# A change to a kernel

A Trainium2 kernel in Tile. Each change is traced through the code before it is run; then its result is given, and at the end why.

## The inputs

From the reference program:

~~~python
D_MODEL = 1024
BATCH = 1
SEQ = 512
DEPTH = 1
HEAD_DIM = 64
N_HEADS_A = 4
N_HEADS_C = 4
N_HEADS_D = 4
CONV_CH = 4 * HEAD_DIM
CONV_K = 3
MIX_WIDTH = (N_HEADS_A + N_HEADS_C + N_HEADS_D) * HEAD_DIM + CONV_CH
N_GROUPS = MIX_WIDTH // HEAD_DIM
BLOCK = 128
CMP_LEN = 32
CMP_STRIDE = 16
CMP_HIDDEN = 256
SEL_BLOCK = 64
N_SELECT = 16
NSA_WINDOW = 512
N_NSA_BRANCH = 3
DILATED_CONFIGS = ((128, 1), (512, 4), (2048, 16))
D_FF = -(-(8 * D_MODEL) // (3 * 256)) * 256
A_COLS = N_HEADS_A * HEAD_DIM + 6 * HEAD_DIM + N_NSA_BRANCH * N_HEADS_A
IN_COLS = A_COLS + 3 * CONV_CH + 3 * N_HEADS_C * HEAD_DIM + 3 * N_HEADS_D * HEAD_DIM
NEG_INF = -1e30
FORCE_SCORE = 1e6
RMS_EPS = 1e-6
D_SSM = 512
SSM_GROUP = 16
N_SSM_GROUPS = D_SSM // SSM_GROUP
SSM_STATE = 64
D_ATTN = D_MODEL - D_SSM
N_Q_HEADS = D_ATTN // HEAD_DIM
N_KV_HEADS = 2
Q_PER_KV = N_Q_HEADS // N_KV_HEADS
KV_DIM = N_KV_HEADS * HEAD_DIM
D_IN = D_SSM + D_ATTN + 2 * KV_DIM
WINDOW = 128
N_BUCKETS = 32
def setup_inputs(seed=0):
    out = dict(first_inputs(seed))
    for name, value in second_inputs(seed + 1).items():
        if name != "x":
            out[name + "_2"] = value
    return out
def setup_inputs(seed=0):
    import zlib
    import numpy as np
    out = dict(_drawn_inputs(seed))
    spreads = {}
    factors = {'b_gate': 2.833,
     'g_q_nsa': 8.0,
     'g_k_cmp': 8.0,
     'g_k_slc': 8.0,
     'g_k_win': 8.0,
     'pe_k_cmp': 6.826,
     'g_q_dil': 8.0,
     'g_k_dil': 7.6,
     'g_out': 3.765,
     'g_ffn': 5.037,
     'b_mod_2': 2.922,
     'norm1_w_2': 6.017,
     'lam_re_2': 64.0,
     'lam_im_2': 46.488,
     'log_dt_2': 55.248,
     'ssm_b_re_2': 64.0,
     'ssm_b_im_2': 64.0,
     'ssm_c_re_2': 64.0,
     'ssm_c_im_2': 59.232,
     'b_glu_2': 64.0,
     'q_norm_w_2': 8.0,
     'k_norm_w_2': 8.0,
     'sinks_2': 188.538,
     'out_norm_ssm_2': 63.76,
     'out_norm_attn_2': 63.328,
     'norm2_w_2': 16.169,
     'conv_b_2': 30.72,
     'rel_bias_2': 8.0}
    for name, (base, spread) in spreads.items():
        noise = np.random.default_rng([zlib.crc32(name.encode()), seed]).standard_normal(out[name].shape)
        drawn = base * np.exp(spread * noise) if base else spread * noise
        out[name] = jnp.asarray(drawn.astype(out[name].dtype))
    for name, factor in factors.items():
        out[name] = (out[name] * factor).astype(out[name].dtype)
    return out
~~~

## The kernel

This version passes the check below. Parts that the changes do not touch are left out, as marked.

~~~python
import numpy as np
from contextlib import ExitStack
import concourse.bass as bass
import concourse.tile as tile
from concourse import mybir
F32 = mybir.dt.float32
F32R = mybir.dt.float32r
AF = mybir.ActivationFunctionType
ALU = mybir.AluOpType
AX = mybir.AxisListType
PSUM = bass.MemoryType.PSUM
DRAM = bass.MemoryType.DRAM
P = 128
S = 512
D = 1024
KD = D // P
NT = S // P
# ... lines 18 to 23 left out
SL_A = [2.0 ** -k for k in (1, 3, 5, 7)]
# ... lines 25 to 28 left out
MORE = 1
NPOS = 2
# ... lines 31 to 43 stand in the diff
          kwa=(512, 576), vwa=(576, 640), gta=(640, 652), cvb=(652, 908), cvc=(908, 1164),
          cvu=(1164, 1420), qc=(1420, 1676), kc=(1676, 1932), vc=(1932, 2188),
          qd=(2188, 2444), kd=(2444, 2700), vd=(2700, 2956))
W1_CHUNKS = [
    ("cmp", _rng(_C["kca"], _C["vca"])),
    ("kv", _rng(_C["ksa"], _C["kwa"], _C["vsa"], _C["vwa"], _C["gta"])),
# ... lines 50 to 54 left out
W5_CHUNKS = [
    ("u0", np.arange(0, 256)), ("u1", np.arange(256, 512)),
    ("kv", np.arange(1024, 1280)), ("q0", np.arange(512, 768)), ("q1", np.arange(768, 1024)),
# ... lines 58 to 124 left out
    mult = ((dist <= 128) * 1 + (dist % 4 == 0) * 1 + (dist % 16 == 0) * 1) * (dist >= 0)
# ... lines 126 to 149 left out
def arrays_of(i):
# ... lines 151 to 153 left out
    for name, items in w_plan().items():
        src = {k: g(k)[0] for k in {it[0] for it in items}}
# ... lines 156 to 176 left out
def build(tc, I, out, PV, PVN, CS, CSN, CS1, CSN1):
# ... lines 178 to 180 left out
    V = nc.vector
    G = nc.gpsimd
    def mm(o, l, r, start, stop, **k):
        nc.tensor.matmul(o, lhsT=l, rhs=r, start=start, stop=stop, **k)
    cpool = st.enter_context(tc.tile_pool(name="cpool", bufs=1))
    wpool = st.enter_context(tc.tile_pool(name="wpool", bufs=2))
# ... lines 187 to 189 left out
    pacc = st.enter_context(tc.tile_pool(name="pacc", bufs=3, space=PSUM))
    psc = st.enter_context(tc.tile_pool(name="psc", bufs=2, space=PSUM))
    ptr = st.enter_context(tc.tile_pool(name="ptr", bufs=2, space=PSUM))
    ppv = st.enter_context(tc.tile_pool(name="ppv", bufs=1, space=PSUM))
    def acc():
        return pacc.tile([P, 512], F32, tag="acc", name="acc")
    def sc():
        return psc.tile([P, 512], F32, tag="sc", name="sc")
    def tr():
        return ptr.tile([P, 512], F32, tag="tr", name="tr")
    def dbg(name, ap):
        if DBG is not None:
            DBG(nc, name, ap)
# ... lines 203 to 206 left out
    def C(n):
        o, w = (CS1 if n in CS1 else CS)[n]
        return (cst1 if n in CS1 else cst)[:, o:o + w]
# ... lines 210 to 217 left out
    def tables(after=None):
# ... lines 219 to 231 left out
    WM = 1072
    def cut(name, j):
        o, nk, n = plan_off[name][j]
        src = I[name][o:o + P * nk * n].rearrange("(p k n) -> p k n", p=P, k=nk)
# ... lines 236 to 242 left out
        return [_Lazy(name, src, c) for c in cuts]
    class _Lazy:
        def __init__(self, name, src, cut):
            self.name, self.src, self.cut, self.parts = name, src, cut, None
        def get(self):
            n = queue.index(self)
            for p_ in queue[:max(n + 1, min(n + 1 + AHEAD, limit[0]))]:
# ... lines 250 to 252 left out
        def load(self):
            k0, k1, c0, c1 = self.cut
            kk_, n = k1 - k0, c1 - c0
            m = kk_ * n
# ... lines 257 to 271 stand in the diff
            for a in after:
                e.enter_context(tc.issue_after(a.ins))
            n = max(i for i, p_ in enumerate(queue) if p_.parts is not None)
            for p_ in queue[n + 1:n + 1 + MORE]:
                p_.load()
    def enqueue(*blocks):
        ps = [cut(*b) for b in blocks]
        for b, p_ in zip(blocks, ps):
            wpieces[b] = p_
        for q in zip(*ps):
            queue.extend(q)
# ... lines 283 to 297 left out
    def pieces(w, m):
        o = []
        for p_ in w:
            ka, kb, ca, cb_ = p_.cut
            if ca <= m * P < cb_:
                hi, lo = p_.get()
# ... lines 304 to 306 left out
    ALL = slice(0, S)
    HALVES = (slice(0, S // 2), slice(S // 2, S))
    def mm3(ps, piece, xx, first, last, cs=ALL):
        _, hi, lo = piece
# ... lines 311 to 313 left out
    def proj_f(ps, w, x, m, k0=0, cs=ALL):
        pc_ = pieces(w, m)
        for n, pc in enumerate(pc_):
            mm3(ps, pc, x[k0 + pc[0]], n == 0, n == len(pc_) - 1, cs)
    def proj_group(group, x, order, cs=ALL):
# ... lines 319 to 326 left out
        for ks in (early, late):
# ... lines 328 to 336 left out
    def proj_t(ps, w, x, t, n):
        c = slice(t * P, (t + 1) * P)
        nk = w[-1].cut[1]
        for p_ in w:
            ka, kb, _, _ = p_.cut
            hi, lo = p_.get()
            for k in range(ka, kb):
                mm(ps[:, :n], x[k][:, 0, c], hi[:, k - ka, :n], k == 0, False)
                mm(ps[:, :n], x[k][:, 0, c], lo[:, k - ka, :n], False, False)
                mm(ps[:, :n], x[k][:, 1, c], hi[:, k - ka, :n], False, k == nk - 1)
    def hl():
        return hlp.tile([P, 2, S], F32R, tag="hl", name="hl")
    def split_scaled(dst, src, scale_col):
        act(dst[:, 0], src, AF.Copy, scale=scale_col)
        V.scalar_tensor_tensor(dst[:, 1], src, scale_col, dst.bitcast(F32)[:, 0], op0=ALU.mult, op1=ALU.subtract)
# ... lines 352 to 357 stand in the diff
    def rsqrt_m2(pool, tag, r, ms):
# ... lines 359 to 361 left out
        V.scalar_tensor_tensor(a, ms, EPS, a, op0=ALU.add, op1=ALU.mult)
        V.scalar_tensor_tensor(r, a, -3.0, r, op0=ALU.add, op1=ALU.mult)
    def head_norm(pool, dst, src, nh, dup):
        sq = pool.tile([P, 256], F32, tag="nsq", bufs=2, name="nsq")
        v3 = sq[:, :nh * HD].rearrange("p (h d) -> p h d", h=nh)
        s3 = src.rearrange("p (h d) -> p h d", h=nh)
        V.tensor_tensor(v3, s3, s3, op=ALU.mult)
        ss = pool.tile([P, nh], F32, tag="nss", bufs=3, name="nss")
        V.tensor_reduce(ss, v3, axis=AX.X, op=ALU.add)
# ... lines 371 to 373 left out
        V.tensor_tensor(a, r, r, op=ALU.mult)
# ... lines 375 to 382 left out
    gcol = {}
    for n, (nm, f) in enumerate((("g_q_nsa", 1 / 1024), ("g_q_dil", 1 / 1024), ("q_norm_w_2", 1 / 1024), ("g_k_cmp", -1 / 128),
                                 ("g_k_slc", -1 / 128), ("g_k_win", -1 / 128), ("g_k_dil", -1 / 128),
                                 ("k_norm_w_2", -1 / 128))):
        V.tensor_scalar(gains[:, n:n + 1], V1(nm), f, None, op0=ALU.mult)
        gcol[nm] = gains[:, n:n + 1]
    for n, nm, w_ in ((8, "g_out", 8), (16, "out_ssm", 4), (20, "out_attn", 4)):
# ... lines 390 to 392 left out
    at = ExitStack()
    ap_ = at.enter_context(tc.tile_pool(name="attn1", bufs=1, reuse_waits="tile"))
# ... lines 395 to 420 left out
    V.tensor_tensor(r_t2, r_tok, r_tok, op=ALU.mult)
    V.scalar_tensor_tensor(r_t2, pr2[:, :NT], EPS, r_t2, op0=ALU.add, op1=ALU.mult)
    V.tensor_scalar(r_t2, r_t2, -0.5, 1.5, op0=ALU.mult, op1=ALU.add)
    V.tensor_tensor(r_tok, r_tok, r_t2, op=ALU.mult)
# ... lines 425 to 427 left out
            b = ap_.tile([P, S], F32, tag="btab", bufs=4, name="btab")
# ... lines 429 to 435 left out
    ps = acc()
    proj_f(ps, w, h, 0)
    kkv = ap_.tile([P, S], F32, tag="w", bufs=NW, name="kkv")
    V.scalar_tensor_tensor(kkv, ps, -0.5, r_bc, op0=ALU.mult, op1=ALU.mult)
    kk = ap_.tile([P, S], F32, tag="w", bufs=NW, name="kk")
    vv = ap_.tile([P, S], F32, tag="w", bufs=NW, name="vv")
# ... lines 442 to 446 left out
    nc.scalar.dma_start(w2c, I["w2c"])
# ... lines 448 to 455 stand in the diff
        proj_t(ps, w, h, t, 268)
        kt = ap_.tile([P, 256], F32, tag="tok", bufs=2, name="tok")
        act(kt[:, :128], ps[:, :128], AF.Copy, scale=r_tok[:, t:t + 1])
        act(vsw[:, t], ps[:, 128:256], AF.Copy, scale=r_tok[:, t:t + 1])
        V.scalar_tensor_tensor(gl[:, t], ps[:, 256:268], r_tok[:, t:t + 1], V1("b_gate"), op0=ALU.mult, op1=ALU.add)
        kn = ap_.tile([P, 2, 2, HD], F32, tag="tokn", bufs=2, name="tokn")
# ... lines 462 to 477 stand in the diff
            proj_t(ps, w, h, t, 256)
            qt = ap_.tile([P, 256], F32, tag="tok", bufs=2, name="tok")
            act(qt, ps[:, :256], AF.Copy, scale=r_tok[:, t:t + 1])
            qn = ap_.tile([P, 4, HD], F32, tag="tokn", bufs=2, name="tokn")
            head_norm(ap_, qn, qt, 4, 1)
            for a in range(2):
# ... lines 484 to 490 stand in the diff
        v = ap_.tile([P, NT, 256], F32, tag="vtok", bufs=2, name="vtok")
        for t in range(NT):
            ps = acc()
            proj_t(ps, w, h, t, 256)
            act(v[:, t], ps[:, :256], AF.Copy, scale=r_tok[:, t:t + 1])
        return v
    qaT = q_heads(2, "g_q_nsa", "qaT")
    pc = sc()
    for n, (src, pe) in enumerate(((kk, "pe_k"), (vv, "pe_v"))):
        kkm = ap_.tile([P, 16, 32], F32, tag="w", bufs=NW, name="kkm")
        V.memset(kkm[:, :, 31:32], 0.0)
        for half in range(2):
            V.tensor_tensor(kkm[:, 8 * half:8 * half + 8, 0:31],
                            src[:, 16 * half:16 * half + 496].rearrange("p (n a l) -> p a n l", n=31, l=2)[:, :, :, 0],
# ... lines 505 to 520 left out
    V.tensor_tensor(hu, hx, hx, op=ALU.mult)
    V.tensor_scalar(hu, hu, c1 * 0.044715, c1, op0=ALU.mult, op1=ALU.add)
    V.tensor_tensor(hu, hu, hx, op=ALU.mult)
    V.tensor_scalar(hu, hu, -2.0, 80.0, op0=ALU.mult, op1=ALU.min)
    act(hu, hu, AF.Exp)
    V.tensor_scalar(hu, hu, 1.0, None, op0=ALU.add)
# ... lines 527 to 530 left out
    pk = sc()
    for n in range(2):
        for m in range(2):
            mm(pk[:, n * HD:(n + 1) * HD], hgr[:, 2 * n + m].rearrange("p r n -> p (r n)"),
# ... lines 535 to 540 left out
    V.tensor_copy(kct, pk[:, 0:HD])
    kcn = ap_.tile([P, 1, 2, HD], F32, name="kcn")
# ... lines 543 to 565 stand in the diff
    V.tensor_tensor(yc, yc, mc.unsqueeze(2).to_broadcast([P, 16, 32]), op=ALU.subtract)
    act(yc.rearrange("p a n -> p (a n)"), yc.rearrange("p a n -> p (a n)"), AF.Exp, scale=-1.0)
    V.tensor_reduce(mc, yc, axis=AX.X, op=ALU.add)
# ... lines 569 to 571 left out
    V.tensor_tensor(yc, yc, mc.unsqueeze(2).to_broadcast([P, 16, 32]), op=ALU.mult)
    ptc = ap_.tile([P, S], F32, tag="w", bufs=NW, name="ptc")
    tp = tr()
# ... lines 575 to 585 stand in the diff
    mixed = [None] * 8
    osb = {}
    def finish_group(k):
        o = osb[k]
        sq = ap_.tile([P, S], F32, tag="w", bufs=NW, name="sq")
        act(sq, o, AF.Square)
        ps = sc()
        mm(ps, C("bd"), sq, True, True)
        rg = ap_.tile([P, S], F32, tag="w", bufs=NW, name="rg")
        rsqrt_m2(ap_, ("w", NW), rg, ps)
        V.scalar_tensor_tensor(o, o, gcol["g_out", k], rg, op0=ALU.mult, op1=ALU.mult)
        mixed[k] = hl()
        split(mixed[k], o)
    btA = bias_tabs(SL_A, None)
# ... lines 600 to 603 left out
    def nsa_tile(i, po):
        c0 = (i % 2) * P
        ml = ap_.tile([P, 8], F32, tag="ml", bufs=2, name="ml")
        sl = ap_.tile([P, 8], F32, tag="sl", bufs=2, name="sl")
        pr = []
# ... lines 609 to 615 stand in the diff
        V.tensor_tensor(sl.rearrange("p (b h) -> p b h", b=2), sl.rearrange("p (b h) -> p b h", b=2),
                        gate[:, i, :, 1:3].rearrange("p h b -> p b h"), op=ALU.mult)
        for c in range(8):
            V.tensor_scalar(pr[c][:, :W], pr[c][:, :W], sl[:, c:c + 1], None, op0=ALU.mult)
        for b in range(2):
            for j in range(i + 1):
                tp = tr()
                for q, hh in enumerate(HORD):
                    nc.tensor.transpose(tp[:, q * P:(q + 1) * P], pr[4 * b + hh][:, j * P:(j + 1) * P], ident)
                pt = ap_.tile([P, S], F32, tag="w", bufs=NW, name="pt")
                if (j + b) % 2:
                    act(pt, tp, AF.Copy)
                else:
                    V.tensor_copy(pt, tp)
                for half in range(2):
                    mm(po.rearrange("p (a c) -> p a c", a=2)[64 * half:64 * half + 64, :, c0:c0 + P],
                       vsw[:, j, 64 * b:64 * b + 64], pt[:, half * 256:half * 256 + 256].rearrange("p (a c) -> p a c", a=2),
                       False, b == 1 and j == i, skip_group_check=True)
    for ih in range(2):
        po = ppv.tile([P, 512], F32, tag="pv", name="po")
        for a in range(2):
            mm(po[:, a * 256:(a + 1) * 256], vblk[:, 2 * a:2 * a + 2].rearrange("p h d -> p (h d)"),
               ptc[:, ih * 256:(ih + 1) * 256], a == 0, False, skip_group_check=True)
        for i in (2 * ih, 2 * ih + 1):
            nsa_tile(i, po)
        for a in range(2):
# ... lines 642 to 672 stand in the diff
                act(a[:, c0:S], a[:, c0:S], AF.Ln, bias=one)
                sp = ap_.tile([P, S], F32, tag="w", bufs=NW, name="sbs")
# ... lines 675 to 684 stand in the diff
                                base=0, channel_multiplier=-1)
                atts[jt] = at_
            for jt in range(NT):
                mm(po[r0:r0 + 64, jt * P:S], vc[:, jt, hh * HD:(hh + 1) * HD], atts[jt][:, jt * P:S],
                   jt == 0, jt == NT - 1, skip_group_check=True)
        evac_o(4 + pair, po, slice(0, S))
    for k in (0, 1):
        finish_group(k)
# ... lines 693 to 699 stand in the diff
        c0 = (i % 2) * P
        ml = ap_.tile([P, 8], F32, tag="ml", bufs=2, name="ml")
# ... lines 702 to 708 stand in the diff
        for c in range(4):
            V.tensor_scalar(pr[c][:, :W], pr[c][:, :W], sl[:, c:c + 1], None, op0=ALU.mult)
        for j in range(i + 1):
            tp = tr()
            for hh in range(4):
                nc.tensor.transpose(tp[:, hh * P:(hh + 1) * P], pr[hh][:, j * P:(j + 1) * P], ident)
            pt = ap_.tile([P, S], F32, tag="w", bufs=NW, name="pt")
            if j % 2:
                act(pt, tp, AF.Copy)
            else:
                V.tensor_copy(pt, tp)
            for hh in range(4):
                half, a = hh % 2, hh // 2
# ... lines 722 to 735 left out
    for nm, j in (("cvc", 9), ("cvu", 10), ("cvb", 11)):
# ... lines 737 to 766 left out
    def tok_norm(pool, parts, r, w="onesD", cs=ALL):
        ps = sc()
        for n, p_ in enumerate(parts):
            mm(ps[:, cs], C(w), p_[:, cs], n == 0, n == len(parts) - 1)
        rsqrt_m2(*pool, r[:, cs], ps[:, cs])
        return r
    def sumtile():
        return cpool.tile([P, S], F32, tag="sqsum", bufs=1, name="sqsum")
    tot = sumtile()
    def w_out1(k, ps):
        xk = ap_.tile([P, S], F32, tag="w", bufs=NW, name="xk")
        nc.sync.dma_start(xk, I["xT"][k * P:(k + 1) * P, :])
        x[k] = xp.tile([P, S], F32, tag="x", name=f"x{k}")
        V.tensor_tensor(x[k], xk, ps, op=ALU.add)
        hk = hl()
        split_scaled(hk, x[k], V1("g_ffn", k))
        h2.append(hk)
        square_sum(tot, k, x[k], ap_, k == 0)
# ... lines 785 to 797 stand in the diff
    d_g = [dpool.tile([P, 1152], F32, name=f"d_g{q}") for q in range(4)]
    d_rot = [dpool.tile([P, 2, 512], F32, name=f"d_rot{q}") for q in range(4)]
# ... lines 800 to 820 left out
    def s5_tables():
# ... lines 822 to 838 left out
        V.tensor_tensor(th, dt, li, op=ALU.mult)
        V.tensor_tensor(mag, dt, lr, op=ALU.mult)
        act(mag, mag, AF.Exp)
        V.tensor_scalar(nn, th, 0.15915494309189535, None, op0=ALU.mult)
        V.tensor_scalar(nn, nn, 12582912.0, None, op0=ALU.add)
# ... lines 844 to 850 left out
        act(uc, rr, AF.Sin, scale=0.5)
        V.tensor_tensor(uc, uc, uc, op=ALU.mult)
# ... lines 853 to 865 left out
        V.tensor_tensor(den, lr, lr, op=ALU.mult)
        V.tensor_tensor(t1, li, li, op=ALU.mult)
        V.tensor_tensor(den, den, t1, op=ALU.add)
        V.reciprocal(den, den)
        V.tensor_scalar(t2, a1, -1.0, None, op0=ALU.add)
        V.tensor_tensor(fre, t2, lr, op=ALU.mult)
        V.tensor_tensor(t1, b1, li, op=ALU.mult)
        V.tensor_tensor(fre, fre, t1, op=ALU.add)
        V.tensor_tensor(fre, fre, den, op=ALU.mult)
        V.tensor_tensor(fim, b1, lr, op=ALU.mult)
        V.tensor_tensor(t1, t2, li, op=ALU.mult)
        V.tensor_tensor(fim, fim, t1, op=ALU.subtract)
        V.tensor_tensor(fim, fim, den, op=ALU.mult)
        V.tensor_scalar(fim, fim, sgn, None, op0=ALU.mult)
        spi = s5p.tile([P, 9, 32], F32, name="spi")
        V.tensor_scalar(spi, pw_i, sgn, None, op0=ALU.mult)
        V.tensor_tensor(mag8, mag, mag, op=ALU.mult)
        V.tensor_tensor(mag8, mag8, mag8, op=ALU.mult)
        V.tensor_tensor(mag8, mag8, mag8, op=ALU.mult)
# ... lines 885 to 895 left out
        for q in range(4):
# ... lines 897 to 921 left out
            for g4 in range(2):
                tp = tr()
# ... lines 924 to 941 left out
            for g in range(8):
                r0 = 32 * (g % 4)
                c0 = (g // 4) * P
                mm(kp[r0:r0 + 16, c0:c0 + P], bb[:, g], gt[:, g, 0:8].rearrange("p k x -> p (k x)"), True, True)
            ks = s5p.tile([P, 256], F32, tag="s5k", bufs=1, name="s5k")
# ... lines 947 to 958 left out
            for n in range(6):
                w_ = 1 << n
                bq = lambda t: t[:, 3 + n, gs].unsqueeze(2).to_broadcast([P, 8, w_])
# ... lines 962 to 969 left out
    def ffn(wn_up, wn_down, hin, hidden, add_down, after=lambda: None, start=None, tail=None):
# ... lines 971 to 1001 left out
    def norm_tail(pool, tot, r, after, hold, before=None):
        def tail(product, evac):
            hold_after(hold)
            ks = list(range(8 - TAIL, 8))
            left = [None, None]
            for k in ks:
                ps = acc()
                product(k, ps, HALVES[0])
                with tc.high_priority():
                    left[0] = evac(k, ps, True, HALVES[0])
            if before is not None:
                before()
            for n, k in enumerate(ks):
                ps = acc() if n < TAIL - 3 else tr() if n < TAIL - 1 else ppv.tile([P, 512], F32, tag="pv", name="ps")
                product(k, ps, HALVES[1])
                with tc.high_priority():
                    if n == NPOS:
                        tok_norm(pool, [tot, left[0]], r, cs=HALVES[0])
                    left[1] = evac(k, ps, True, HALVES[1])
            after(HALVES[0])
            with tc.high_priority():
                tok_norm(pool, [tot, left[1]], r, cs=HALVES[1])
            after(HALVES[1])
        return tail
    def ftile(nm):
        return fp.tile([P, S], F32, tag="f", bufs=4, name=nm)
# ... lines 1028 to 1034 left out
        V.tensor_tensor(u, u, t, op=ALU.mult)
# ... lines 1036 to 1038 left out
    tot = sumtile()
# ... lines 1040 to 1048 left out
    def down1(k, ps, last, cs=ALL):
# ... lines 1050 to 1067 left out
    wu = [weights("w5", 0), weights("w5", 1)]
    group = []
    def start_u(cs):
        if cs is HALVES[0]:
# ... lines 1072 to 1074 left out
            for n, (nm, o) in enumerate((("norm1", 8), ("norm2", 32))):
                V.tensor_scalar(a1[:, n * 8:n * 8 + 8], modT[:, o:o + 8], 1.0, -0.5, op0=ALU.add, op1=ALU.mult)
                V.tensor_tensor(a1[:, n * 8:n * 8 + 8], a1[:, n * 8:n * 8 + 8], V1(nm), op=ALU.mult)
        with tc.high_priority():
            ends = modulated(0, r3, h, cs, ftile)
        if not group:
# ... lines 1081 to 1093 stand in the diff
    zs, z2s, cs, ss, sps, ets, tts, gts = {}, {}, {}, {}, {}, {}, {}, {}
    def s5_load(qs):
        for q in qs:
            ets[q] = tab("et")
            nc.sync.dma_start(ets[q], d_et[q])
            cs[q], ss[q] = wt("co"), wt("si")
            nc.sync.dma_start(cs[q], d_rot[q][:, 0])
            nc.sync.dma_start(ss[q], d_rot[q][:, 1])
    def s5_load2(qs):
        for q in qs:
            tts[q] = tab("tt")
            nc.sync.dma_start(tts[q], d_t[q].rearrange("p g x -> p (g x)"))
            gts[q] = bp.tile([P, 8, 9 * 16], F32, tag="tabg", bufs=2, name="gt")
            nc.sync.dma_start(gts[q].rearrange("p g x -> p (g x)"), d_g[q])
    s5_load((0, 1))
    s5_load2((0, 1))
    s5_load((2, 3))
    def u_out(q, ps):
        t = wt("uT").rearrange("p (s c) -> p s c", s=8)
        act(t, ps.rearrange("p (c s) -> p s c", s=8), AF.Copy)
        nc.scalar.dma_start(d_u[q // 2][q % 2 * 8:q % 2 * 8 + 8].rearrange("g h s c -> (g h) (s c)"), t.rearrange("p s c -> p (s c)"))
# ... lines 1115 to 1139 stand in the diff
            mm(pw[:, g * 64:g * 64 + 64], ets[q][:, g * P:(g + 1) * P], ua[:, q * 8 + g], True, True)
        zs[q] = wt("z")
        act(zs[q], pw, AF.Copy)
    def s5_b(q):
        z, z2 = zs[q], wt("z2")
        z2s[q] = z2
        m8 = wt("m8")
        m83 = m8.rearrange("p (g c) -> p g c", g=8)
        G.tensor_copy(m83, mag8[:, q * 8:q * 8 + 8].unsqueeze(2).to_broadcast([P, 8, 64]))
        G.memset(m83[:, :, 0:1], 0.0)
        px = acc()
        mm(px, C("psw1"), z, True, True)
        V.tensor_tensor(z2, px, ss[q], op=ALU.mult)
        V.tensor_tensor(z, z, cs[q], op=ALU.mult)
        V.tensor_tensor(z, z, z2, op=ALU.add)
        V.tensor_tensor_scan(z2, m8, z, 0.0, ALU.mult, ALU.add)
    def s5_c(q):
# ... lines 1157 to 1161 left out
        V.tensor_tensor(z, px, ss[q], op=ALU.mult)
        V.tensor_tensor(z2, z2, cs[q], op=ALU.mult)
        sp = bp.tile([P, 8, 65], F32, tag="sp", bufs=2, name="sp")
        sps[q] = sp
# ... lines 1166 to 1171 left out
        py = acc()
# ... lines 1173 to 1191 left out
    tokn = {}
    def kv_p(t):
        ps = acc()
        proj_t(ps, wkv[0], h, t, 256)
        kt = bp.tile([P, 256], F32, tag="tok", bufs=2, name="tok")
        act(kt[:, :128], ps[:, :128], AF.Copy)
        act(v2[:, t], ps[:, 128:256], AF.Copy)
        kn = bp.tile([P, 2, 2, HD], F32, tag="tokn", bufs=3, name="tokn")
        head_norm(bp, kn, kt[:, :128], 2, 2)
        tokn["k", t] = kn.rearrange("p h a d -> p h (a d)")
    def q_p(n):
        j, t = n // 4, n % 4
        ps = acc()
        proj_t(ps, wkv[1 + j], h, t, 256)
        qt = bp.tile([P, 256], F32, tag="tok", bufs=2, name="tok")
        act(qt, ps[:, :256], AF.Copy)
# ... lines 1208 to 1223 stand in the diff
    def keep(k, src, cs, tot, first, gain):
        act(mixed[k][:, 0, cs], src, AF.Copy, scale=gain)
        V.scalar_tensor_tensor(mixed[k][:, 1, cs], src, gain, mixed[k].bitcast(F32)[:, 0, cs], op0=ALU.mult, op1=ALU.subtract)
        if first:
            act(tot[:, cs], src, AF.Square)
        else:
            sq = wt("sq")
            act(sq[:, cs], src, AF.Square)
            V.tensor_tensor(tot[:, cs], tot[:, cs], sq[:, cs], op=ALU.add)
    def window(n):
        kv, i = n // 4, n % 4
        return kv, i, max(i - 1, 0), (i - max(i - 1, 0) + 1) * P
    def swa_s(n):
        kv, i, j0, W = window(n)
        if i == 0:
            relbs[kv] = tab("relb").rearrange("p (h y) -> p h y", h=4)
            nc.sync.dma_start(relbs[kv].rearrange("p h y -> p (h y)"), I["relb"][:, kv * 1024:(kv + 1) * 1024])
            V.tensor_scalar(relbs[kv], relbs[kv], -1.0, None, op0=ALU.mult)
        ml = bp.tile([P, 4], F32, tag="ml", bufs=2, name="ml")
        sl = bp.tile([P, 4], F32, tag="sl", bufs=2, name="sl")
        se = bp.tile([P, 4], F32, tag="se", bufs=2, name="se")
# ... lines 1245 to 1254 stand in the diff
                                       ALU.add, ALU.min, ml[:, hh:hh + 1])
        ns = nsink[:, 4 * kv:4 * kv + 4]
        V.tensor_tensor(ml, ml, ns, op=ALU.min)
        V.tensor_tensor(se, ml, ns, op=ALU.subtract)
        act(se, se, AF.Exp)
        for hh in range(4):
            act(pr[:, hh, :W], pr[:, hh, :W], AF.Exp, scale=-1.0, bias=ml[:, hh:hh + 1], accum_out=sl[:, hh:hh + 1])
        V.tensor_tensor(sl, sl, se, op=ALU.add)
        V.reciprocal(sl, sl)
        V.tensor_tensor(pr[:, :, :W], pr[:, :, :W], sl.unsqueeze(2).to_broadcast([P, 4, W]), op=ALU.mult)
        probs[n] = pr
    def swa_t(n):
        kv, i, j0, W = window(n)
        for j in range(j0, i + 1):
            tp = tr()
# ... lines 1270 to 1277 left out
    def swa_v(n):
        kv, i, j0, W = window(n)
        if i % 2 == 0:
            pvs[kv] = ppv.tile([P, 512], F32, tag="pv", name="po")
        po = pvs[kv]
        c0 = (i % 2) * P
# ... lines 1284 to 1289 left out
        if i % 2:
            for a in range(2):
                k = 2 * kv + a
                keep(4 + k, po[:, a * 256:(a + 1) * 256], HALVES[i // 2], tot_a, k == 0, V1("out_attn", k))
    def glu(k):
        ps = acc()
        proj_f(ps, weights("w6", k // 2), zhl, k % 2)
        sg = wt("sg")
        act(sg, ps, AF.Exp, scale=-1.0, bias=nbg[:, k:k + 1])
        V.tensor_scalar(sg, sg, 1.0, None, op0=ALU.add)
        V.reciprocal(sg, sg)
        y = wt("yss")
        V.tensor_tensor(y.rearrange("p (c s) -> p s c", s=8), zT[k].rearrange("p (s c) -> p s c", s=8),
                        sg.rearrange("p (s c) -> p s c", s=8), op=ALU.mult)
# ... lines 1304 to 1312 stand in the diff
        x[k] = xp.tile([P, S], F32, tag="x", name=f"x4_{k}")
        nc.sync.dma_start(x[k], d_x[k])
        t = wt("xs")
        V.scalar_tensor_tensor(t, ps, gm[:, k:k + 1], r_s, op0=ALU.mult, op1=ALU.mult)
        G.tensor_tensor(x[k], x[k], t, op=ALU.add)
    steps = dict(U=u_last, a=s5_a, b=s5_b, c=s5_c, d=s5_d, e=s5_e, kp=kv_p, kt=kv_t, qp=q_p, qt=q_t,
                 s=swa_s, t=swa_t, v=swa_v, g=glu, R=norm_s, p=ssm_out, A=norm_a)
    with tc.manual_schedule(engines={mybir.EngineType.PE}):
# ... lines 1321 to 1326 stand in the diff
        V.scalar_tensor_tensor(t[:, cs], ps[:, cs], gm[:, k:k + 1], r_a[:, cs], op0=ALU.mult, op1=ALU.mult)
        V.tensor_tensor(x[k][:, cs], x[k][:, cs], t[:, cs], op=ALU.add)
        dbg(f"x4_{k}", x[k])
        return sum_squares(tot, k, x[k], cs, sq8 if k == 7 else wt("sq"))
    h2 = [None] * 8
    r4 = wt("r4")
    sq8 = wt("sq8")
    first8 = [("w8", 0, 0, 0), ("w8", 0, 0, 1), ("w8", 0, 1, 0)]
    started = {}
    def start_ffn2(cs):
        with tc.high_priority():
            ends = modulated(1, r4, h2, cs, wt)
        if not started:
            for _, j, m, a in first8:
                started[j, m, a] = acc()
        proj_group([(started[j, m, a], weights("w8", 2 * j + a), m) for _, j, m, a in first8], h2, range(KD), cs)
        if cs is HALVES[1]:
            go_on(*ends)
    def product(k, ps, cs):
        proj_f(ps, weights("w7", 4 + k // 2), mixed, k % 2, k0=4, cs=cs)
    for k in range(8 - TAIL):
# ... lines 1348 to 1355 stand in the diff
    def conv_ff(ps, k):
        t = ftile("cf")
        act(t, ps, AF.Identity, scale=V1("conv_w2", 3 * k + 2), bias=V1("conv_b2", k))
# ... lines 1359 to 1366 left out
        V.tensor_tensor(a, a, b, op=ALU.mult)
# ... lines 1368 to 1370 left out
    def down2(k, ps, last):
        V.scalar_tensor_tensor(x[k], ps, modT[:, 40 + k:41 + k], x[k], op0=ALU.mult, op1=ALU.add)
        if last:
# ... lines 1374 to 1379 stand in the diff
    arrays = arrays_of(inputs)
# ... lines 1381 to 1397 left out
~~~

## The check

Each version is built for the chip and then run in the instruction-level simulator with its race detector on. The run must end, and the outputs must be finite and agree with the reference within bounds. A version can fail by a data race, a semaphore race, a deadlock, NaN or inf, wrong values, a read of memory that it has not written, or a refusal by the build. The simulator fills memory that was never written with NaN and refuses most reads of bytes that still belong to an earlier tile. Tile gives a tile its slot at its first write; tiles of one tag take their slots in the order in which the code first writes them, while other ready work may be reordered; a deadlock over slots is found when the kernel is built. The race detector takes semaphore waits and drains, with what follows from them, as order. Queue order serves between TensorE's matmuls and transposes, except in the row-tile case below; on another engine it does not order a compute instruction's write after an earlier compute instruction's read, whatever the distance. It also counts as data races, when nothing orders them, two engines on one PSUM bank and 32-partition quadrant, reads included; two matmuls from different row tiles of one tiling mode into one bank and quadrant; and two Pool instructions in which different Q7 cores both read or both write the same 16 partitions, the cores being counted from each operand's start partition. A wait on an engine's compute instruction covers its earlier compute instructions. Most reads of SBUF or PSUM bytes last written under another tensor's name are refused, padding included.

## Change 1, to the kernel above

~~~diff
--- before.py
+++ after.py
@@ -31,13 +31,15 @@
 TAIL = 4
 ZP = 0
 ORDER = "U kp0 kp1 kt0 kp2 kt1 kp3 kt2 a0 a1 kt3 qp0 b0 b1 a2 a3 qp1 qt0 c0 c1 qp2 qt1 b2 b3 d0 qp3 qt2 c2 c3 d1 qp4 qt3 s0 d2 qp5 qt4 t0 s1 d3 qp6 qt5 v0 t1 s2 e0 qp7 qt6 v1 t2 s3 qt7 v2 t3 s4 e1 v3 g0 t4 s5 g1 g2 v4 t5 s6 g3 v5 t6 R s7 p0 v6 t7 p1 p2 v7 p3 A p4 p5 p6 p7"
-NW = 14
+NW = 10
 NHL = 5
+NHL1 = 3
+NSP = (1, 1, 2, 2)
 SUM_E = "vector"
 POOL_LO = ()
 LAG = 3
 NRAW = 2
-NW2 = 15
+NW2 = 10
 def _rng(*r):
     return np.concatenate([np.arange(a, b) for a, b in r])
 _C = dict(qa=(0, 256), kca=(256, 320), vca=(320, 384), ksa=(384, 448), vsa=(448, 512),
@@ -257,15 +259,24 @@
             v = lambda t: t[:, :m].rearrange("p (k n) -> p k n", k=kk_)
             raw = wpool.tile([P, WM], F32, tag="raw", bufs=NRAW, name="raw")
             nc.sync.dma_start(v(raw), self.src[:, k0:k1, c0:c1])
-            hi = wpool.tile([P, WM], F32R, tag="whi", bufs=NHL, name="whi")
-            lo = wpool.tile([P, WM], F32R, tag="wlo", bufs=NHL, name="wlo")
+            more = NHL - NHL1 if len(wpools) > 1 else 0
+            n = loaded[0] % (NHL1 + more)
+            loaded[0] += 1
+            wp, b = (wpools[0], NHL1) if n < NHL1 else (wpools[1], more)
+            hi = wp.tile([P, WM], F32R, tag="whi", bufs=b, name="whi")
+            lo = wp.tile([P, WM], F32R, tag="wlo", bufs=b, name="wlo")
             act(hi[:, :m], raw[:, :m], AF.Copy)
             E = G if self.name in POOL_LO else V
             E.tensor_tensor(lo[:, :m], raw[:, :m], hi.bitcast(F32)[:, :m], op=ALU.subtract)
             self.parts = v(hi), v(lo)
-    wpieces, queue, limit = {}, [], [1 << 30]
+    wpieces, queue, limit, loaded, wpools = {}, [], [1 << 30], [0], [wpool]
     def hold_after(piece):
         limit[0] = queue.index(piece) + 1
+    def more_weights():
+        e = ExitStack()
+        wpools.append(e.enter_context(tc.tile_pool(name="wpool2", bufs=1, reuse_waits="tile")))
+        loaded[0] = 0
+        return e
     def go_on(*after):
         limit[0] = 1 << 30
         with ExitStack() as e:
@@ -352,6 +363,16 @@
     def split(dst, src):
         act(dst[:, 0], src, AF.Copy)
         V.tensor_tensor(dst[:, 1], src, dst.bitcast(F32)[:, 0], op=ALU.subtract)
+    def stack_two(dst, src, scale, cs=ALL):
+        for n in range(2):
+            r, q = slice(64 * n, 64 * n + 64), slice(64 - 64 * n, 128 - 64 * n)
+            sc_ = scale if isinstance(scale, float) else scale[r]
+            act(dst[r, n, cs], src[r], AF.Copy, scale=sc_)
+            V.scalar_tensor_tensor(dst[q, n, cs], src[r], sc_, dst.bitcast(F32)[r, n, cs], op0=ALU.mult, op1=ALU.subtract)
+    def stacked_product(ps, q, qs, k, ks, half, start, stop):
+        r = slice(64 * half, 64 * half + 64)
+        mm(ps, q[:, half, qs], k[:, 0, ks], start, False, skip_group_check=True)
+        mm(ps, q[r, half, qs], k[r, 1, ks], False, stop, skip_group_check=True)
     def rsqrt_(o, ms, scale=1.0):
         act(o, ms, AF.Ln, scale=scale, bias=eps)
         act(o, o, AF.Exp, scale=-0.5)
@@ -448,8 +469,8 @@
     w = weights("w1", 1)
     vsw = ap_.tile([P, NT, 128], F32, name="vsw")
     gl = ap_.tile([P, NT, 12], F32, name="gl")
-    ksT = ap_.tile([P, S], F32, tag="qkT", bufs=8, name="ksT")
-    kwT = ap_.tile([P, S], F32, tag="qkT", bufs=8, name="kwT")
+    ksT = ap_.tile([P, 2, S], F32R, tag="qkT", bufs=6, name="ksT")
+    kwT = ap_.tile([P, 2, S], F32R, tag="qkT", bufs=6, name="kwT")
     tks, tkw = tr(), tr()
     for t in range(NT):
         ps = acc()
@@ -462,16 +483,23 @@
         head_norm(ap_, kn, kt[:, :128], 2, 2)
         nc.tensor.transpose(tks[:, t * P:(t + 1) * P], kn[:, 0].rearrange("p a d -> p (a d)"), ident)
         nc.tensor.transpose(tkw[:, t * P:(t + 1) * P], kn[:, 1].rearrange("p a d -> p (a d)"), ident)
-    act(ksT, tks, AF.Copy, scale=gcol["g_k_slc"])
-    act(kwT, tkw, AF.Copy, scale=gcol["g_k_win"])
+    split_scaled(ksT, tks, gcol["g_k_slc"])
+    split_scaled(kwT, tkw, gcol["g_k_win"])
     gate = ap_.tile([P, NT, 4, 3], F32, name="gate")
     g2 = gate.rearrange("p t h b -> p (t h b)")
     act(g2, gl.rearrange("p t c -> p (t c)"), AF.Exp, scale=-1.0)
     V.tensor_scalar(g2, g2, 1.0, None, op0=ALU.add)
     V.reciprocal(g2, g2)
-    def q_heads(j, g, nm):
+    def double_two(dst, src, scale):
+        for n in range(2):
+            r, q = slice(64 * n, 64 * n + 64), slice(64 - 64 * n, 128 - 64 * n)
+            sc_ = scale if isinstance(scale, float) else scale[r]
+            act(dst[n][r, 0], src[r], AF.Copy, scale=sc_)
+            V.scalar_tensor_tensor(dst[n][r, 1], src[r], sc_, dst[n].bitcast(F32)[r, 0], op0=ALU.mult, op1=ALU.subtract)
+            G.tensor_copy(dst[n][q, 0], dst[n].bitcast(F32)[r, 0])
+    def q_heads(j, g, nm, keys=False):
         w = weights("w1", j)
-        outs = [ap_.tile([P, S], F32, tag="qkT", bufs=8, name=f"{nm}{a}") for a in range(2)]
+        outs = [ap_.tile([P, 2, S], F32R, tag="qkT", bufs=6, name=f"{nm}{a}") for a in range(4 if keys else 2)]
         tq = [tr(), tr()]
         for t in range(NT):
             ps = acc()
@@ -484,7 +512,10 @@
                 nc.tensor.transpose(tq[a][:, t * P:(t + 1) * P],
                                     qn[:, 2 * a:2 * a + 2].rearrange("p a d -> p (a d)"), ident)
         for a in range(2):
-            act(outs[a], tq[a], AF.Copy, scale=gcol[g])
+            if keys:
+                double_two(outs[2 * a:2 * a + 2], tq[a], gcol[g])
+            else:
+                stack_two(outs[a], tq[a], gcol[g])
         return outs
     def v_tok(j):
         w = weights("w1", j)
@@ -543,23 +574,23 @@
     head_norm(ap_, kcn, kct, 1, 2)
     pk2 = sc()
     nc.tensor.transpose(pk2[:, :32], kcn[0:32, 0].rearrange("p a d -> p (a d)"), ident[0:32, 0:32])
-    kcT = ap_.tile([P, 2, 32], F32, name="kcT")
-    V.memset(kcT, 0.0)
-    for a in range(2):
-        r0 = 64 * a
-        act(kcT[r0:r0 + 64, a], pk2[r0:r0 + 64, :32], AF.Copy, scale=gcol["g_k_cmp"][r0:r0 + 64])
-    dbg("kcT", kcT)
+    kcT = ap_.tile([P, 2, 32], F32R, name="kcT")
+    split_scaled(kcT, pk2[:, :32], gcol["g_k_cmp"])
     dbg("vblk", vblk)
     cbias = ap_.tile([P, NT, 4, 32], F32, tag="w", bufs=NW, name="cbias")
     for hh in range(4):
         V.tensor_scalar(cbias[:, :, hh], C("distc").rearrange("p (t n) -> p t n", t=NT), SL_A[hh], None, op0=ALU.mult)
-    psx = sc()
-    for i in range(NT):
+    yc = ap_.tile([P, 16, 32], F32, tag="w", bufs=NW, name="yc")
+    for half in range(2):
+        psx = sc()
+        for i in range(NT):
+            for a in range(2):
+                c = (i * 2 + a) * 32
+                stacked_product(psx[:, c:c + 32], qaT[a], slice(i * P, i * P + P), kcT, slice(0, 32), half, True, True)
         for a in range(2):
-            mm(psx[:, (i * 2 + a) * 64:(i * 2 + a + 1) * 64], qaT[a][:, i * P:(i + 1) * P],
-               kcT.rearrange("p a n -> p (a n)"), True, True)
-    yc = ap_.tile([P, 16, 32], F32, tag="w", bufs=NW, name="yc")
-    V.tensor_tensor(yc.rearrange("p a n -> p (a n)"), psx, cbias.rearrange("p t h n -> p (t h n)"), op=ALU.add)
+            n = 2 * a + half
+            V.tensor_tensor(yc.rearrange("p (t h) n -> p t h n", h=4)[:, :, n],
+                            psx[:, :256].rearrange("p (t a n) -> p t a n", a=2, n=32)[:, :, a], cbias[:, :, n], op=ALU.add)
     mc = ap_.tile([P, 16], F32, name="mc")
     V.tensor_reduce(mc, yc, axis=AX.X, op=ALU.min)
     V.tensor_scalar(mc, mc, 1e20, None, op0=ALU.min)
@@ -575,11 +606,10 @@
     for i in range(NT):
         nc.tensor.transpose(tp[:, i * P:(i + 1) * P], yc[:, 4 * i:4 * i + 4].rearrange("p a n -> p (a n)"), ident)
     V.tensor_copy(ptc, tp)
-    def scores(qt, kt, hh, i, j0, btab, m, s, nm):
-        r0 = 64 * (hh % 2)
-        W = (i - j0 + 1) * P
+    def scores(qt, kt, hh, i, btab, m):
+        W = (i + 1) * P
         ps = sc()
-        mm(ps[:, :W], qt[r0:r0 + 64, i * P:(i + 1) * P], kt[r0:r0 + 64, j0 * P:(i + 1) * P], True, True)
+        stacked_product(ps[:, :W], qt, slice(i * P, (i + 1) * P), kt, slice(0, W), hh % 2, True, True)
         y = ap_.tile([P, S], F32, tag="w", bufs=NW, name="prob")
         V.tensor_tensor_reduce(y[:, :W], ps[:, :W], btab, 1.0, 3e38, ALU.add, ALU.min, m)
         return y, W
@@ -609,7 +639,7 @@
         for b, kt in enumerate((ksT, kwT)):
             for hh in range(4):
                 c = 4 * b + hh
-                y, W = scores(qaT[hh // 2], kt, hh, i, 0, btA[hh][:, 384 - P * i:512], ml[:, c:c + 1], None, "n")
+                y, W = scores(qaT[hh // 2], kt, hh, i, btA[hh][:, 384 - P * i:512], ml[:, c:c + 1])
                 act(y[:, :W], y[:, :W], AF.Exp, scale=-1.0, bias=ml[:, c:c + 1], accum_out=sl[:, c:c + 1])
                 pr.append(y)
         V.reciprocal(sl, sl)
@@ -642,31 +672,38 @@
             evac_o(a, po[:, a * 256:(a + 1) * 256], slice(ih * 256, ih * 256 + 256))
     dbg("osb0", osb[0])
     dbg("osb1", osb[1])
-    def proj_fm(j, scale, nm):
+    def proj_fm(j, scale, nm, keys):
         w = weights("w1", j)
-        outs = []
+        outs = [ap_.tile([P, 2, S], F32R, tag="qkT", bufs=6, name=f"{nm}{a}") for a in range(4 if keys else 2)]
         for m in range(2):
             ps = acc()
             proj_f(ps, w, h, m)
-            t = ap_.tile([P, S], F32, tag="qkT", bufs=8, name=f"{nm}{m}")
+            t = ap_.tile([P, S], F32, tag="w", bufs=NW, name="qk")
             V.scalar_tensor_tensor(t, ps, -0.5 * scale, r_bc, op0=ALU.mult, op1=ALU.mult)
-            outs.append(t)
+            if keys:
+                double_two(outs[2 * m:2 * m + 2], t, 1.0)
+            else:
+                stack_two(outs[m], t, 1.0)
         return outs
-    qcT = proj_fm(3, 0.125, "qcT")
-    kcTt = proj_fm(4, 1.0, "kcTt")
+    qcT = proj_fm(3, 0.125, "qcT", False)
+    kcTt = proj_fm(4, 1.0, "kcTt", True)
+    tris = ap_.tile([P, 2, P], F32R, name="tris")
+    act(tris[:, 0], C("ntri"), AF.Copy)
+    act(tris[:, 1], C("nones"), AF.Copy)
     vc = v_tok(5)
     for pair in range(2):
         po = ppv.tile([P, 512], F32, tag="pv", name="po")
         for hf in range(2):
             r0 = 64 * hf
             hh = 2 * pair + hf
-            q, k = qcT[pair], kcTt[pair]
+            q, k = qcT[pair], kcTt[hh]
             sps, atts = {}, {}
             for jt in range(NT - 1, -1, -1):
                 c0 = jt * P
                 N = S - c0
                 z = sc()
-                mm(z[:, c0:S], k[r0:r0 + 64, c0:c0 + P], q[r0:r0 + 64, c0:S], True, False, skip_group_check=True)
+                mm(z[:, c0:S], k[:, 0, c0:c0 + P], q[:, hf, c0:S], True, False, skip_group_check=True)
+                mm(z[:, c0:S], k[r0:r0 + 64, 1, c0:c0 + P], q[r0:r0 + 64, hf, c0:S], False, False, skip_group_check=True)
                 a = ap_.tile([P, S], F32, tag="w", bufs=NW, name="sba")
                 act(a[:, c0:S], z[:, c0:S], AF.Abs)
                 act(a[:, c0:S], a[:, c0:S], AF.Exp, scale=-1.0)
@@ -675,10 +712,14 @@
                 V.scalar_tensor_tensor(sp[:, c0:S], z[:, c0:S], 0.0, a[:, c0:S], op0=ALU.max, op1=ALU.add)
                 G.affine_select(sp[:, c0:c0 + P], sp[:, c0:c0 + P], pattern=[[1, P]], compare_op=ALU.is_gt, fill=0.0,
                                 base=0, channel_multiplier=-1)
-                sps[jt] = sp
+                sph = ap_.tile([P, 2, N], F32R, tag=f"sph{jt}", bufs=NSP[jt], name="sph")
+                V.tensor_copy(sph[:, 0], sp[:, c0:S])
+                V.tensor_tensor(sph[:, 1], sp[:, c0:S], sph.bitcast(F32)[:, 0], op=ALU.subtract)
+                sps[jt] = sph
                 for j2 in range(NT - 1, jt - 1, -1):
-                    mm(z[:, j2 * P:S], C("ntri") if j2 == jt else C("nones"), sps[j2][:, j2 * P:S],
-                       False, j2 == jt, skip_group_check=True)
+                    for n in range(2):
+                        mm(z[:, j2 * P:S], tris[:, int(j2 != jt)], sps[j2][:, n],
+                           False, j2 == jt and n == 1, skip_group_check=True)
                 at_ = ap_.tile([P, S], F32, tag="w", bufs=NW, name="prob")
                 act(at_[:, c0:S], z[:, c0:S], AF.Exp)
                 G.affine_select(at_[:, c0:c0 + P], at_[:, c0:c0 + P], pattern=[[1, P]], compare_op=ALU.is_gt, fill=0.0,
@@ -693,7 +734,7 @@
     dbg("osb4", osb[4])
     dbg("osb5", osb[5])
     qdT = q_heads(6, "g_q_dil", "qdT")
-    kdT = q_heads(7, "g_k_dil", "kdT")
+    kdT = q_heads(7, "g_k_dil", "kdT", True)
     vd = v_tok(8)
     btD = bias_tabs(SL_D, C("nlm"))
     def dil_tile(i, po):
@@ -702,7 +743,7 @@
         sl = ap_.tile([P, 8], F32, tag="sl", bufs=2, name="sl")
         pr = []
         for hh in range(4):
-            y, W = scores(qdT[hh // 2], kdT[hh // 2], hh, i, 0, btD[hh][:, 384 - P * i:512], ml[:, hh:hh + 1], None, "d")
+            y, W = scores(qdT[hh // 2], kdT[hh], hh, i, btD[hh][:, 384 - P * i:512], ml[:, hh:hh + 1])
             act(y[:, :W], y[:, :W], AF.Exp, scale=-1.0, bias=ml[:, hh:hh + 1], accum_out=sl[:, hh:hh + 1])
             pr.append(y)
         V.reciprocal(sl[:, :4], sl[:, :4])
@@ -785,13 +826,14 @@
         dbg(f"x2_{k}", x[k])
     ww = [weights("w2", j) for j in range(4)]
     proj_late(ww, mixed, (0, 1, 4, 5), (6, 7, 2, 3), w_out1)
-    r2 = cpool.tile([P, S], F32, name="r2")
-    tok_norm((ap_, ("w", NW)), [tot], r2)
     at.close()
+    wmore = more_weights()
     ff = ExitStack()
     s5p = ff.enter_context(tc.tile_pool(name="s5p", bufs=1, reuse_waits="tile"))
     hidp = ff.enter_context(tc.tile_pool(name="hid1", bufs=8, reuse_waits="tile"))
     fp = ff.enter_context(tc.tile_pool(name="ff1", bufs=1, reuse_waits="tile"))
+    r2 = fp.tile([P, S], F32, name="r2")
+    tok_norm((fp, ("f", 4)), [tot], r2)
     modT = cpool.tile([P, 48], F32, name="modT")
     mag8 = cpool.tile([P, 32], F32, name="mag8")
     d_et = [dpool.tile([P, 1024], F32, name=f"d_et{q}") for q in range(4)]
@@ -1081,13 +1123,19 @@
             group.extend((acc(), wu[q // 2], q % 2) for q in range(3))
         proj_group(group, h, range(KD), cs)
         if cs is HALVES[1]:
+            wpools.pop()
+            ps = tr()
+            proj_f(ps, wu[1], h, 1)
+            group.append((ps, None, None))
             go_on(*ends)
     ffn("w3", "w4", h2, hidden1, down1, fill, tail=norm_tail((fp, ("f", 4)), tot, r3, start_u, wu[1][0], lambda: tables(last_silu[0])))
     ff.close()
-    a2 = ExitStack()
+    wmore.close()
+    a2, a3 = ExitStack(), ExitStack()
+    bq = a3.enter_context(tc.tile_pool(name="attn2r", bufs=1, side="right", reuse_waits="tile"))
     bp = a2.enter_context(tc.tile_pool(name="attn2", bufs=1, reuse_waits="tile"))
     def wt(nm):
-        return bp.tile([P, S], F32, tag="w", bufs=NW2, name=nm)
+        return bq.tile([P, S], F32, tag="w", bufs=NW2, name=nm)
     def tab(nm):
         return bp.tile([P, 1024], F32, tag="tab", bufs=6, name=nm)
     zT, zhl = [], []
@@ -1115,25 +1163,22 @@
     wkv = [weights("w5", 2 + j) for j in range(3)]
     ua = bp.tile([P, 32, 64], F32, name="ua")
     v2 = bp.tile([P, NT, 128], F32, name="v2")
-    k2T = [wt(f"k2T{a}") for a in range(2)]
-    q2T = [wt(f"q2T{a}") for a in range(4)]
+    k2T = [bp.tile([P, 2, S], F32R, name=f"k2T{a}") for a in range(2)]
+    q2T = [bp.tile([P, 2, S], F32R, name=f"q2T{a}") for a in range(4)]
     nsink = bp.tile([P, 8], F32, name="nsink")
     V.tensor_scalar(nsink, V1("sinks"), -1.0, None, op0=ALU.mult)
     nbg = bp.tile([P, 4], F32, name="nbg")
     V.tensor_scalar(nbg, V1("b_glu"), -1.0, None, op0=ALU.mult)
-    gm = bp.tile([P, 8], F32, name="gm")
+    gm = bq.tile([P, 8], F32, name="gm")
     V.tensor_scalar(gm, modT[:, 16:24], -0.5, None, op0=ALU.mult)
     def u_load(n):
         for s in range(8):
             nc.gpsimd.dma_start(ua[16 * s:16 * s + 16, 16 * n:16 * n + 16], d_u[n].rearrange("g h s c -> s h g c")[7 - s])
     def u_last():
-        for q in range(3):
+        for q in range(4):
             u_out(q, group[q][0])
-        u_load(0)
-        ps = acc()
-        proj_f(ps, wu[1], h, 1)
-        u_out(3, ps)
-        u_load(1)
+            if q % 2:
+                u_load(q // 2)
     def s5_a(q):
         pw = acc()
         for g in range(8):
@@ -1208,16 +1253,23 @@
         qn = bp.tile([P, 2, 2, HD], F32, tag="tokn", bufs=3, name="tokn")
         head_norm(bp, qn.rearrange("p h a d -> p (h a) d"), qt, 4, 1)
         tokn["q", n] = qn.rearrange("p h a d -> p h (a d)")
-    def to_heads(src, dst, t, g):
+    def to_heads(src):
         tp = tr()
         for a in range(2):
             nc.tensor.transpose(tp[:, a * P:(a + 1) * P], src[:, a], ident)
+        return tp
+    def kv_t(t):
+        tp = to_heads(tokn["k", t])
+        cs, g = slice(t * P, (t + 1) * P), gcol["k_norm_w_2"]
         for a in range(2):
-            act(dst[a][:, t * P:(t + 1) * P], tp[:, a * P:(a + 1) * P], AF.Copy, scale=gcol[g])
-    def kv_t(t):
-        to_heads(tokn["k", t], k2T, t, "k_norm_w_2")
+            act(k2T[a][:, 0, cs], tp[:, a * P:(a + 1) * P], AF.Copy, scale=g)
+            V.scalar_tensor_tensor(k2T[a][:, 1, cs], tp[:, a * P:(a + 1) * P], g, k2T[a].bitcast(F32)[:, 0, cs],
+                                   op0=ALU.mult, op1=ALU.subtract)
     def q_t(n):
-        to_heads(tokn["q", n], q2T[2 * (n // 4):2 * (n // 4) + 2], n % 4, "q_norm_w_2")
+        tp = to_heads(tokn["q", n])
+        t = n % 4
+        for a in range(2):
+            stack_two(q2T[2 * (n // 4) + a], tp[:, a * P:(a + 1) * P], gcol["q_norm_w_2"], slice(t * P, (t + 1) * P))
     mixed = [hl() for _ in range(8)]
     relbs, probs, pvs = {}, {}, {}
     tot_s, tot_a, r_s, r_a = (wt(n) for n in ("tot_s", "tot_a", "r_s", "r_a"))
@@ -1245,10 +1297,9 @@
         pr = tab("prob2").rearrange("p (h y) -> p h y", h=4)
         for half in range(2):
             ps = sc()
-            r0 = 64 * half
             for a in range(2):
-                mm(ps[:, a * 256:a * 256 + W], q2T[2 * kv + a][r0:r0 + 64, i * P:(i + 1) * P],
-                   k2T[kv][r0:r0 + 64, j0 * P:(i + 1) * P], True, True)
+                stacked_product(ps[:, a * 256:a * 256 + W], q2T[2 * kv + a], slice(i * P, (i + 1) * P),
+                                k2T[kv], slice(j0 * P, (i + 1) * P), half, True, True)
             for a in range(2):
                 hh = 2 * a + half
                 V.tensor_tensor_reduce(pr[:, hh, :W], ps[:, a * 256:a * 256 + W], relbs[kv][:, hh, 256 - W:256], 1.0, 3e38,
@@ -1304,9 +1355,9 @@
         dbg(f"yssm_{k}", y)
         keep(k, y, ALL, tot_s, k == 0, V1("out_ssm", k))
     def norm_s():
-        tok_norm((bp, ("w", NW2)), [tot_s], r_s, "ones512")
+        tok_norm((bq, ("w", NW2)), [tot_s], r_s, "ones512")
     def norm_a():
-        tok_norm((bp, ("w", NW2)), [tot_a], r_a, "ones512")
+        tok_norm((bq, ("w", NW2)), [tot_a], r_a, "ones512")
     def ssm_out(k):
         ps = acc()
         proj_f(ps, weights("w7", k // 2), mixed, k % 2)
@@ -1321,6 +1372,8 @@
         for step in ORDER.split():
             name = step.rstrip("0123456789")
             steps[name](*([int(step[len(name):])] if step != name else []))
+    a2.close()
+    wmore = more_weights()
     tot = sumtile()
     def w_out2(k, ps, last, cs=ALL):
         t = wt("xa")
@@ -1348,8 +1401,8 @@
         ps = acc()
         product(k, ps, ALL)
         w_out2(k, ps, True)
-    norm_tail((bp, ("w", NW2)), tot, r4, start_ffn2, wpieces["w8", 0][1])(product, w_out2)
-    a2.close()
+    norm_tail((bq, ("w", NW2)), tot, r4, start_ffn2, wpieces["w8", 0][1])(product, w_out2)
+    a3.close()
     ff = ExitStack()
     hidp = ff.enter_context(tc.tile_pool(name="hid2", bufs=8, reuse_waits="tile"))
     fp = ff.enter_context(tc.tile_pool(name="ff2", bufs=1, reuse_waits="tile"))
@@ -1374,6 +1427,7 @@
             nc.sync.dma_start(out[k * P:(k + 1) * P, :], x[k])
     ffn("w8", "w9", h2, hidden2, down2, start=started)
     ff.close()
+    wmore.close()
     st.close()
 def _make(inputs):
     import concourse.bacc as _bacc
~~~

### Trace

1. The hunks in order.
   - Constants: `NW` 14 to 10, `NW2` 15 to 10, new `NHL1`, `NSP`.
   - Weight loading: whi/wlo are split over `wpool` and an optional `wpool2`.
   - `stack_two`, `stacked_product`: F32R hi/lo score operands.
   - `ksT`, `kwT`, q and k heads: tag qkT, now `[P, 2, S]` with 6 buffers; `double_two` adds a Pool copy.
   - `kcT`, `psx`, `yc`: one `sc()` bank per half.
   - `scores` and its callers: new arguments.
   - `proj_fm`, `tris`, `sph`: stick-breaking operands become F32R pairs.
   - `r2` moves to `fp`; `more_weights` opens and closes around stages.
   - `start_u` computes a fourth u group in `tr()`; `u_last` only evacuates.
   - `wt` moves to `bq`; `k2T`, `q2T` and `gm` change pool or tag.
   - `kv_t`, `q_t`, `swa_s`: stacked products.
   - `norm_s`, `norm_a`, tail: pool `bq`; `a2` closes early.

2. Does the stacked product compute the right sum? For half 0, `stack_two` puts q hi in rows 0..63 and q lo in rows 64..127 of plane 0. The first matmul, over 128 rows, needs k hi duplicated. `ksT` comes from `head_norm(..., 2, 2)`, both copies transposed, so it is duplicated. The second adds q hi times k lo over rows 0..63. Three terms result, and the omitted lo·lo term is small. For half 1 the row ranges swap. This holds.

3. Keys of distinct heads: `double_two` writes `dst[n][r, 0]`, `dst[n][r, 1]` and copies hi into `dst[n][q, 0]`. Rows `q` of plane 1 stay unwritten. The second product reads only `k[r, 1]`, with `r` matching `hh % 2`, and the callers use `kdT[hh]` and `kcTt[hh]`. No unwritten row is read.

4. Could two row tiles meet in one PSUM bank? Inside one `stacked_product` the matmuls have K=128 and K=64. Within one `ps` the half is fixed: `psx = sc()` is inside `for half`, and `swa_s` likewise. The 64-row matmuls of one bank share one row tile. Closed.

5. Stick-breaking: for jt=3, N=128, sph is `[P, 2, 128]`; for jt=0, N=512. `sps[j2][:, n]` has width S − 128·j2, as has `z[:, j2 * P:S]`. `tris[:, 0]` is used at j2 == jt, the old ntri. Stop falls on j2 == jt, n == 1, the last matmul. NSP gives every jt at least one slot. Widths agree.

6. Pool copies: `G.tensor_copy(dst[n][q, 0], ...[r, 0])` for n=1 reads partitions 64..127, with cores counted from 64 (cores 0..3), while a full-width `affine_select` touches them with cores 4..7. The first `affine_select` follows a matmul that needs only `kcTt[0]`. Is it ordered with the copies for `kcTt[1..3]`? The printed lines show no direct data dependence; whether Tile adds a wait is not visible. This stays a possible race, not a certain one.

7. Tag w in the first stage, NW=10: in `nsa_tile`, `ptc` stays live (1), `pr` holds 8, and `pt` takes 1, so 10. The next `prob` waits on transposes of the previous tile, which do not depend on it. It fits exactly on the printed lines. In stick-breaking, four `atts` plus `sba` and `sbs` make 6.

8. Tag w in the second attention stage, NW2=10. First writes in code order:
   - `s5_load((0, 1))` and `s5_load((2, 3))` each write `wt("co"), wt("si")` twice: 8 slots.
   - U: `uT`, four times, each released when its DMA to `d_u` completes. They rotate through the two remaining slots.
   - kp and kt steps: `k2T` now has its own storage in `bp`, so 0 slots.
   - a0: `zs[q] = wt("z")`, slot 9.
   - a1: `z`, slot 10.
   - b0: `m8`, written by `G.tensor_copy(m83, ...)`, is the eleventh; `z2`, written by `V.tensor_tensor(z2, px, ss[q], ...)`, the twelfth.

9. Can any of the ten be released before `m8` is written? `zs[0]` is read and rewritten in `s5_b(0)`, then by `V.tensor_tensor_scan(z2, m8, z, ...)`, which needs `m8`. `zs[1]` is read in b1, whose own `z2` and `m8` are first written after b0's. `cs[0]` and `ss[0]` are read again in `s5_c(0)`: `V.tensor_tensor(z, px, ss[q], ...)` and `V.tensor_tensor(z2, z2, cs[q], ...)`. The latter needs b0's scan result. `cs/ss` 1, 2 and 3 are read in b and c of their own q, each needing a later `z2` and `m8`. All ten owners therefore wait on something behind the blocked first write.

10. Might reordering help? The table loads of q=2,3 are ready early, but tiles of one tag are first written in code order, so those four slots are taken before z. The PE order is also fixed by `manual_schedule`: a0 a1, then b0 b1. No printed line frees a slot.

11. Does the count agree with the old constant? Old code: 8 tables + `k2T` 2 + z0, z1 + b0's `z2` + b1's `z2` and `m8` = 15 = old `NW2`. Then a2's z takes the slot of the released `m8`. The z of a3, a sixteenth tile, can wait for c0 because c0's inputs already exist, if c0 needs no new w slot; its left-out lines would have to agree. Moving `k2T` out lowers the b1 peak to 13. `q2T` is first written only at qt0, so its move gives nothing at b0. The new limit is 10 against 12 in b0 and 13 in b1.

12. The fourth u group in `tr()`: it holds one of two ptr slots until `u_out(3)`, which precedes the first `kt0`. The three acc slots are released by the same U step. It closes.

13. Weighing: the numerics, row tiles and stick-breaking widths hold; the Pool copies are only a possible race. The slot shortage for tag w at b0 follows from the printed order on every schedule, and such a cycle is found at build, ahead of any simulated race. The forecast is a deadlock over slots of `wt` in `bq`.

Verdict before the run: it deadlocks (chance of passing: 12 in 100).

### Result

The version deadlocked.

~~~text
DeadlockException: Deadlock detected!
Tile sp_7613 (needed by I-7614, InstMemset from kernel.py::1211) is waiting for a slot of tag 'sp' (without tag= or offset=, a tile's tag is its name) of pool 'attn2' (bufs=2); all of that tag's slots are held by sp_7437, sp_7444.
Tile gt_7603 (needed by I-7604, InstDMACopy from kernel.py::1155) is waiting for a slot of tag 'tabg' of pool 'attn2' (bufs=2); all of that tag's slots are held by gt_6982, gt_6986.
Tile whi_7309 (needed by I-7311, InstActivation from kernel.py::268) is waiting for a slot of tag 'whi' (without tag= or offset=, a tile's tag is its name) of pool 'wpool' (bufs=3); all of that tag's slots are held by whi_7065, whi_7083, whi_7291.
Tile raw_7674 (needed by I-7675, InstDMACopy from kernel.py::261) is waiting for a slot of tag 'raw' (without tag= or offset=, a tile's tag is its name) of pool 'wpool' (bufs=2); all of that tag's slots are held by raw_7307, raw_7656.
Tile m8_7341 (needed by I-7342, InstTensorCopy from kernel.py::1193) is waiting for a slot of tag 'w' of pool 'attn2r' (bufs=10); all of that tag's slots are held by co_6970, co_6976, co_6990, co_6996, si_6971, si_6977, si_6991, si_6997, z_7268, z_7279.
Tile acc_7371 (needed by I-7372, InstMatmult from kernel.py::186) is waiting for a slot of tag 'acc' (without tag= or offset=, a tile's tag is its name) of pool 'pacc' (bufs=3); all of that tag's slots are held by acc_7344, acc_7354, acc_7360.
If the tiles on a line above must be live at the same time, raise bufs= for their tag or give some of them another tag.
  line 1449, in kernel: nc, feed = _make(inputs)
  line 1444, in _make: with tile.TileContext(nc) as tc:
~~~

## Trying a fix

Steps 8 to 11 found this: `m8_7341` needs a slot of tag w in `attn2r`, whose 10 belong to eight `co`/`si` tiles, `z_7268` and `z_7279`. The repair takes the `co`/`si` pairs of q=2,3 after `s5_c(0)` and `s5_c(1)`, and sets 12 slots.

~~~diff
--- before.py
+++ after.py
@@ -40,5 +40,5 @@
 LAG = 3
 NRAW = 2
-NW2 = 10
+NW2 = 12
 def _rng(*r):
     return np.concatenate([np.arange(a, b) for a, b in r])
@@ -1141,11 +1141,14 @@
     zT, zhl = [], []
     zs, z2s, cs, ss, sps, ets, tts, gts = {}, {}, {}, {}, {}, {}, {}, {}
+    def s5_rot(q):
+        cs[q], ss[q] = wt("co"), wt("si")
+        nc.sync.dma_start(cs[q], d_rot[q][:, 0])
+        nc.sync.dma_start(ss[q], d_rot[q][:, 1])
     def s5_load(qs):
         for q in qs:
             ets[q] = tab("et")
             nc.sync.dma_start(ets[q], d_et[q])
-            cs[q], ss[q] = wt("co"), wt("si")
-            nc.sync.dma_start(cs[q], d_rot[q][:, 0])
-            nc.sync.dma_start(ss[q], d_rot[q][:, 1])
+            if q < 2:
+                s5_rot(q)
     def s5_load2(qs):
         for q in qs:
@@ -1209,4 +1212,6 @@
         sp = bp.tile([P, 8, 65], F32, tag="sp", bufs=2, name="sp")
         sps[q] = sp
+        if q < 2:
+            s5_rot(q + 2)
         V.memset(sp[:, :, 0:1], 0.0)
         V.tensor_tensor(sp[:, :, 1:65], z.rearrange("p (g c) -> p g c", g=8),
~~~

Four early tables, four `z` and two `z2` make 10 by a3, within 12; c0 and c1 then free slots for the later pairs. Against the passing kernel, two more slots cost 4096 bytes per partition, while smaller weight buffers and the moved `r2` leave about 4864, so space should fit. Risks are the left-out w tiles, the tail, which formerly had 15 slots, and the possible race of the Pool copies in `double_two` with `affine_select`. Chance of passing: 58 in 100.

The patched version passed the check.

The run confirms that the patch removes the deadlock over tag w, and the check reported no second fault; the patched version was not run on a chip. It cures the fault. The byte count of the try leaves terms out: the 4864 bytes per partition are what change 1 saves against the passing kernel in this stage, 17152 by the weight buffers, 10240 by five slots of tag w and 2048 by `r2`, less 24576 for the new `k2T` and `q2T`. The two slots given back take 4096 of them. It gives up the early loading of the `co`/`si` pairs of q=2,3, whose first writes now stand in `s5_c(0)` and `s5_c(1)`, behind the `z` of a3 in the order of the tag, and two of the five slots saved. The later loads and `NW2 = 12` were not tested apart. By the count of step 11, 12 slots alone fall short of the 13 that b1 needs; whether the later loads alone would do with 10 slots is not shown. What the left-out lines need of tag w was a guess.

## Why change 1 failed

Deciding rule: a tile takes its slot at its first write, and tiles of one tag are first written in code order, so a first write without a slot blocks every later one of that tag. That is the stated rule of Tile. A cycle follows when every holder's last use depends on the blocked write.

Before the change these lines were protected by `NW2 = 15`: the tag held `k2T` as well and still had room for the `m8` and `z2` tiles of `b0` and `b1`. Moving `k2T` out freed two slots there, while the cut took five. The waits on `acc`, `raw`, `whi`, `tabg` and `sp` are likely downstream.

On a chip. The build stops while the instructions are being ordered, so no program exists and nothing reaches a chip.

The trace in hindsight. The forecast of the trace was right, by the real cause. Steps 8 and 9 decided it. Step 1 is false in one detail: "`u_last` only evacuates"; it also calls `u_load(q // 2)` after q = 1 and 3. The recounts of 12 in b0, 13 in b1 and 15 in the old code hold. Step 11's remark on a3 rested on left-out lines of `s5_c` and said so. The Pool-core doubt of step 6 concerns lines that the patched version keeps, and its check reported no race. The fit at `NW = 10` in step 7 also passed there.

To carry over. When `bufs` of a shared tag is cut, list the tag's first writes in code order, counting early-loaded tables as live until their last reader, and see whether each next first write finds a free slot, or a holder whose last use does not depend on that write.
